# A change to a kernel

A Trainium2 kernel in raw Bass. Each change is traced through the code before it is run; then its result is given, and at the end why.

## The inputs

From the reference program:

~~~python
D_MODEL = 1024
BATCH = 1
SEQ = 256
DEPTH = 2
D_MIX = D_MODEL
RET_HEADS = 4
RET_HEAD_DIM = 128
RET_WIDTH = RET_HEADS * RET_HEAD_DIM
RET_CHUNK = 128
GDN_HEADS = 4
GDN_HEAD_DIM = 128
GDN_WIDTH = GDN_HEADS * GDN_HEAD_DIM
GDN_CHUNK = 64
CONV_K = 5
D_FF = 2816
MEM_LEN = 256
XATTN_HEADS = 4
XATTN_HEAD_DIM = D_MODEL // XATTN_HEADS
ROPE_BASE = 10000.0
NORM_EPS = 1e-6
N_SUBLAYERS = 4
IN_COLS = 4 * RET_WIDTH + 4 * GDN_WIDTH + 4 * GDN_HEADS
IN_SPLITS = (RET_WIDTH, 2 * RET_WIDTH, 3 * RET_WIDTH, 4 * RET_WIDTH,
             4 * RET_WIDTH + 3 * GDN_WIDTH, 4 * RET_WIDTH + 4 * GDN_WIDTH,
             4 * RET_WIDTH + 4 * GDN_WIDTH + 2 * GDN_HEADS)
DEPTH_2 = 1
SSM_EXPAND = 2
SSM_D_INNER = SSM_EXPAND * D_MODEL
SSM_HEAD_DIM = 64
SSM_N_HEADS = SSM_D_INNER // SSM_HEAD_DIM
SSM_N_GROUPS = 4
SSM_D_STATE = 128
SSM_CONV = 4
SSM_CHUNK = 128
SSM_CONV_DIM = SSM_D_INNER + 2 * SSM_N_GROUPS * SSM_D_STATE
ATT_HEAD_DIM = 128
ATT_HEADS_PER_GROUP = 4
def setup_inputs(seed=0):
    out = dict(first_inputs(seed))
    for name, value in second_inputs(seed + 1).items():
        if name != "x":
            out[name + "_2"] = value
    return out
def setup_inputs(seed=0):
    import zlib
    import numpy as np
    out = dict(_drawn_inputs(seed))
    spreads = {}
    factors = {'gdn_norm': 3.676,
     'norm_mix_2': 3.123,
     'b_gate_2': 22.393,
     'conv_b_2': 8.0,
     'd_skip_2': 30.528,
     'ssm_norm_2': 5.119,
     'norm_ffn_2': 3.335}
    for name, (base, spread) in spreads.items():
        noise = np.random.default_rng([zlib.crc32(name.encode()), seed]).standard_normal(out[name].shape)
        drawn = base * np.exp(spread * noise) if base else spread * noise
        out[name] = __import__('jax').numpy.asarray(drawn.astype(out[name].dtype))
    for name, factor in factors.items():
        out[name] = (out[name] * factor).astype(out[name].dtype)
    return out
~~~

## The kernel

This version passes the check below. Parts that the changes do not touch are left out, as marked.

~~~python
from contextlib import ExitStack
import numpy as np
import concourse.bass as bass
from concourse import mybir
F32 = mybir.dt.float32
F32R = mybir.dt.float32r
I32 = mybir.dt.int32
AF = mybir.ActivationFunctionType
ALU = mybir.AluOpType
AX = mybir.AxisListType.X
P = 128
SEQ = 256
NT = SEQ // P
D = 1024
KT = D // P
# ... lines 16 to 20 left out
UNIT = 2048
RING = 4
LAND = 5
# ... lines 24 to 52 left out
    direction, half = (i % 32) // 4 % 2, i % 2
# ... lines 54 to 80 left out
    half = np.arange(64, dtype=np.float32)
# ... lines 82 to 85 left out
class Prog:
    def __init__(self, eng):
        self.e, self.n = eng, {}
    def count(self, name, k=1):
        self.n[name] = self.n.get(name, 0) + k
        return self.n[name]
    def skip(self, name, k=1):
        self.n[name] = self.n.get(name, 0) + k
    def value(self, name, value):
        return value
def build(nc, a, out):
    ctx = ExitStack()
    with ctx:
# ... lines 99 to 104 left out
        sems = Sems()
        whi = [sb(f"whi{i}", [P, UNIT], F32R) for i in range(RING)]
        land0 = nc.sbuf_base
        sb("landing", [P, LAND * UNIT])
        raw = [nc.alloc_sbuf_tensor_at(f"raw{i}", [P, UNIT], F32, offset=land0 + 4 * UNIT * i) for i in range(LAND)]
        wlo = [nc.alloc_sbuf_tensor_at(f"wlo{i}", [P, UNIT], F32R, offset=land0 + 4 * UNIT * i) for i in range(LAND)]
        x = sb("x", [P, NT, D])
        u_base = nc.sbuf_base
        sb("u_region", [P, 4096])
        uT_parts = nc.alloc_sbuf_tensor_at("uT", [P, 2, KT, SEQ], F32R, offset=u_base)
        uT = [uT_parts[:, i] for i in range(2)]
# ... lines 116 to 122 left out
        rows = sb("rows", [P, 3, D])
# ... lines 124 to 127 left out
        st = sb("st", [P, 64])
        A = 15616
        arena_base = nc.sbuf_base
        arena = sb("arena", [P, A])
        psum = ctx.enter_context(nc.psum_tensor("bank", [P, 8, 512], F32))
        bank = [psum[:, i] for i in range(8)]
# ... lines 134 to 137 left out
        def view(off, *dims):
            n = int(np.prod(dims))
            v = arena[:, off:off + n]
            if len(dims) == 2:
                return v.rearrange("p (a b) -> p a b", a=dims[0])
            if len(dims) == 3:
# ... lines 144 to 149 stand in the diff
        def h_slot(c, i):
            return h_last[i][:, :, :] if c == CH - 1 else hT[i][:, 2 * (c % 2):2 * (c % 2) + 2, :]
        def chunk_banks(c):
# ... lines 153 to 159 left out
        ub = view(6192, NT, D)
        tmpn = view(8240, NT, D)
        junk = view(10288, D)
        memx = view(11312, NT, D)
# ... lines 164 to 168 left out
        osb = view(9264, NT, D)
# ... lines 170 to 207 left out
        run = sb("run", [P, 2, SEQ], F32R)
# ... lines 209 to 221 left out
        ysb = view(13568, NT, D)
# ... lines 223 to 227 left out
        def seen(t):
            return slice(t * P, t * P + (t + 1) * P)
# ... lines 230 to 252 left out
            return b[:, dr * P:(dr + 1) * P].rearrange("p (n s) -> p n s", s=1 << l)
        block = ctx.enter_context(nc.Block())
        @block.sync
# ... lines 256 to 265 stand in the diff
            sp.dma_start(lvl_f32, a["lvl"]).then_inc(sems["lvl_in"], 16)
            for n in range(3, N_UNITS):
                if n >= LAND:
                    sp.wait_ge(sems["unit_done"], n - LAND + 1)
                sp.dma_start(raw[n % LAND][:], a["w"][n]).then_inc(sems[f"raw_landed{n % LAND}"], 16)
            for t in range(NT):
                sp.wait_ge(sems["out_ready"], t + 1)
                sp.dma_start(out[0, t * P:(t + 1) * P, :], x[:, t, :]).then_inc(sems["stored"], 16)
            sp.wait_ge(sems["stored"], 16 * NT)
        @block.gpsimd
        def _(pool):
            p = Prog(pool)
            def masks_of(l):
                for h in range(HEADS):
# ... lines 280 to 285 left out
                    pool.tensor_tensor(LM[h].rearrange("p (a b) d -> p a b d", a=2), LT[h].rearrange("p (a b) d -> p a b d", a=2),
                                       m[:, :, None, :].to_broadcast((P, 2, 2, P)), ALU.mult).then_inc(sems["level"], 1)
            def score_masks():
                for h in range(HEADS):
                    pool.wait_ge(sems["pt_raw"], p.count("pt_raw"))
                    pool.tensor_tensor(PT[h], PT[h], msk4[:, :, :], ALU.mult).then_inc(sems["pt_masked"], 1)
# ... lines 292 to 297 stand in the diff
                                           ALU.subtract)
                r.then_inc(sems["w_lo"], 1)
                if n == 8:
# ... lines 301 to 316 left out
        def _(act):
            p = Prog(act)
            state = {"split": 0, "row": 0}
            def fn(o, i, f, **k):
                return act.activation(o, i, f, **k)
            def split(k=1):
                for _ in range(k):
                    n = state["split"]
                    if n >= N_UNITS:
                        return
                    s, b = n % RING, n % LAND
                    act.wait_ge(sems[f"raw_landed{b}"], p.count(f"raw_landed{b}", 16))
                    if n >= RING:
                        act.wait_ge(sems["unit_done"], p.value("unit_done", n - RING + 1))
                    fn(whi[s][:], raw[b][:], AF.Copy).then_inc(sems["w_hi"], 1)
                    state["split"] += 1
            def split_to(u):
                split(max(0, min(u + RING, N_UNITS) - state["split"]))
# ... lines 335 to 342 stand in the diff
            def root(o, i, n, eps=None):
                act.drain()
                return fn(o, i, AF.Sqrt, scale=1.0 / n, bias=st[:, 60:61] if eps is None else eps)
            def sum_root(t, c0, n, eps, ready, done, source):
                for h in range(2):
                    ready(h)
                    r = fn(junk[:, h * 512:(h + 1) * 512], source(h), AF.Square,
                           accum_out=st[:, c0 + 2 * h + t:c0 + 2 * h + t + 1])
                    if done == "rms_post":
                        r.then_inc(sems["squared"], 1)
                    act.drain()
                    if h == 0:
                        fn(st[:, c0 + 4 + t:c0 + 5 + t], st[:, c0 + t:c0 + t + 1], AF.Identity, scale=1.0 / n, bias=eps)
                fn(st[:, c0 + 6 + t:c0 + 7 + t], st[:, c0 + 2 + t:c0 + 3 + t], AF.Sqrt, scale=1.0 / n,
                   bias=st[:, c0 + 4 + t:c0 + 5 + t]).then_inc(sems[done], 1)
            def post_root(t, half, last):
# ... lines 359 to 363 left out
                sum_root(t, 40, D * half * half, st[:, 60:61] if half == 1.0 else st[:, 61:62],
                         rows_ready, "rms_post", lambda h: bank[2 * t + h][:, :])
            def pre_root(t):
                def x_ready(h):
                    b = 2 * t + h
# ... lines 369 to 378 stand in the diff
                    act.wait_ge(sems[f"act_bank{b}"], p.count(f"act_bank{b}"))
                    fn(uT[0][:, 4 * h:4 * h + 4, t * P:(t + 1) * P], bank[b][:, :].rearrange("p (a b) -> p a b", a=4), AF.Copy)\
                        .then_inc(sems["u_hi"], 1)
            def boundary(half, last):
# ... lines 383 to 385 left out
                split()
                u_hi(0)
# ... lines 388 to 390 left out
                split()
                u_hi(1)
                split()
            def hi_parts(dst, banks, n0=0):
                for n, b in enumerate(banks, n0):
                    act.wait_ge(sems[f"act_bank{b}"], p.count(f"act_bank{b}"))
                    fn(dst[0][:, 2 * n:2 * n + 2, :], bank[b][:, :].rearrange("p (a b) -> p a b", a=2), AF.Copy)\
                        .then_inc(sems["hi_part"], 1)
            def ffn(u0, memory=False, late=None):
                for c in range(CH):
                    if c in (0, CH - 1):
                        chunk_by_token(u0, c)
                    else:
                        chunk_by_rows(u0, c, memory)
                        if c < CH - 2:
                            split()
                    if memory and c == 1:
                        memory_roots()
                    if c == 4 and memory:
                        row()
                    if c == CH - 3 and late:
                        late()
            def chunk_by_token(u0, c):
# ... lines 414 to 428 left out
                fn(h_slot(c, 0), bank[b[0]][:, :].rearrange("p (a b) -> p a b", a=2), AF.Copy).then_inc(sems["h_hi"], 1)
# ... lines 430 to 433 left out
            def chunk_by_rows(u0, c, memory):
                act.wait_ge(sems["unit_done"], u0 + 3 * c)
                fn(gate_low, halves(4, 1), AF.Copy).then_inc(sems["gate_low"], 1)
# ... lines 437 to 443 left out
                fn(up_low, halves(6, 1), AF.Copy).then_inc(sems["up_low"], 1)
                if memory and c in (4, 5):
                    memory_hi(c - 4, 4)
                split()
                act.wait_ge(sems["h_sum"], p.count("h_sum"))
                fn(h_slot(c, 0), halves(6, 0), AF.Copy).then_inc(sems["h_hi"], 1)
            row()
            act.wait_ge(sems["eps_set"], p.count("eps_set"))
            root_table()
            def rotary_tables():
# ... lines 454 to 457 left out
                fn(cosT[:, :], cosT[:, :], AF.Square)
                act.drain()
                fn(cosT[:, :], cosT[:, :], AF.Copy, scale=-2.0, bias=1.0).then_inc(sems["trig"], 1)
            def memory_roots():
                act.wait_ge(sems["mem_in"], p.count("mem_in", 16))
                for t in range(NT):
                    fn(junk[:, :], memx[:, t, :], AF.Square, accum_out=st[:, t:t + 1])
                    root(st[:, t:t + 1], st[:, t:t + 1], D).then_inc(sems["mem_rms"], 1)
            def memory_scaled(t, b0):
                act.wait_ge(sems["mem_recip"], p.count("mem_recip"))
                for h in range(2):
                    fn(bank[b0 + h][:, :], memx[:, t, h * 512:(h + 1) * 512], AF.Identity, scale=st[:, t:t + 1])\
                        .then_inc(sems["mem_raw"], 1)
            def memory_hi(t, b0):
                for h in range(2):
                    b = b0 + h
                    act.wait_ge(sems[f"act_bank{b}"], p.count(f"act_bank{b}"))
                    fn(mT[0][:, 4 * h:4 * h + 4, t * P:(t + 1) * P], bank[b][:, :].rearrange("p (a b) -> p a b", a=4), AF.Copy)\
                        .then_inc(sems["mem_hi"], 1)
            for L in range(DEPTH):
# ... lines 478 to 487 stand in the diff
                    boundary(0.5, base - 1)
                row()
                act.dma_start(memx, a["mem"]).then_inc(sems["mem_in"], 16)
                row()
                if L == 0:
                    row()
# ... lines 494 to 496 left out
                row()
                row()
                m0 = base + FFN_UNITS
                def tok_out(j, b):
# ... lines 501 to 506 left out
                    if j < 2:
                        fn(rv[:, j, :], bank[b][:, :], AF.Copy).then_inc(sems["tok_out"], 1)
# ... lines 509 to 512 left out
                if L == 0:
                    act.wait_ge(sems["cst_in"], p.count("cst_in", 16))
                    fn(sel[:, :], cst[:, C_SEL:C_SEL + 32], AF.Copy)
                fn(ab[0], small[:, S_AB:S_AB + P], AF.Copy).then_inc(sems["ab_hi"], 1)
# ... lines 517 to 521 left out
                def conv_out(g):
                    act.wait_ge(sems["conv"], p.count("conv", 2))
                    r = fn(cout[:, 4 * g:4 * g + 4, :], cout[:, 4 * g:4 * g + 4, :], AF.Silu)
                    if g < 2:
                        act.drain()
                        fn(sq[:, 4 * g:4 * g + 4, :], cout[:, 4 * g:4 * g + 4, :], AF.Square).then_inc(sems["squares"], 1)
# ... lines 528 to 555 left out
                def swap(j):
# ... lines 557 to 562 left out
                    fn(sw[j % 2][64:128], bv[0:64], AF.Copy).then_inc(sems["swapped"], 1)
# ... lines 564 to 570 left out
                fn(run[0:8, :, :], bank[4][0:8, :].rearrange("p (a b) -> p a b", a=2), AF.Copy).then_inc(sems["run_hi"], 1)
# ... lines 572 to 609 left out
                for t in range(NT):
                    act.wait_ge(sems["ret_centered"], p.count("ret_centered"))
                    for h in range(HEADS):
                        fn(rt[t].rearrange("p a b -> p (a b)")[:, h * P:(h + 1) * P], bank[3 + t][:, h * P:(h + 1) * P], AF.Square,
                           accum_out=st[:, 12 + 4 * t + h:13 + 4 * t + h])
                root(st[:, 12:20], st[:, 12:20], P).then_inc(sems["ret_rms"], 1)
                for j in range(4):
                    b = product_bank[j]
                    act.wait_ge(sems[f"act_bank{b}"], p.count(f"act_bank{b}"))
                    fn((ktok if j < 2 else vtok)[:, j % 2, :], bank[b][:, :], AF.Copy).then_inc(sems[f"act_read{b}"], 1)
# ... lines 620 to 632 left out
                for h in range(HEADS):
                    b = step_bank(4, h)
                    act.wait_ge(sems["gdn_out"], p.count("gdn_out"))
                    for t in range(NT):
                        fn(rt[t].rearrange("p a b -> p (a b)")[:, h * P:(h + 1) * P], bank[b][:, t * P:(t + 1) * P], AF.Square,
                           accum_out=st[:, 20 + 4 * t + h:21 + 4 * t + h])
                root(st[:, 20:28], st[:, 20:28], P).then_inc(sems["gdn_rms"], 1)
# ... lines 640 to 685 left out
                for t in range(NT):
# ... lines 687 to 690 left out
                    fn(qtok_pair[:, :, t, :], bank[t][:, :].rearrange("p (a b) -> p a b", a=2), AF.Copy).then_inc(sems["q_tok"], 1)
# ... lines 692 to 735 left out
            fn(wdt[0], small[:, Z_WD:Z_WD + 256], AF.Copy).then_inc(sems["wdt_hi"], 1)
# ... lines 737 to 745 left out
            def conv_silu(g, part):
                act.wait_ge(sems["conv"], p.count("conv", 1 if part else 2))
# ... lines 748 to 768 left out
            fn(run_ssm[0:32, :], bank[7][0:32, 0:SEQ], AF.Copy).then_inc(sems["run_hi"], 1)
# ... lines 770 to 775 left out
            def y_roots(g):
                for t in range(NT):
                    act.wait_ge(sems["y_raw"], p.count("y_raw"))
                    fn(junk2, ysb[:, t, (g % 2) * 512:(g % 2 + 1) * 512], AF.Square, accum_out=st[:, 10 + t:11 + t])
                    root(st[:, 10 + t:11 + t], st[:, 10 + t:11 + t], 512).then_inc(sems["y_rms"], 1)
            conv_silu(0, 1)
            for g in range(SSM_GROUPS):
# ... lines 783 to 790 left out
                fn(Ssb, bank[0][:, :], AF.Copy).then_inc(sems["act_read0"], 1)
# ... lines 792 to 813 left out
            def swap(pr, j):
# ... lines 815 to 820 left out
                fn(sw2[j % 2][64:128], bv[0:64], AF.Copy).then_inc(sems["swapped"], 1)
                split_to(u + 1)
            def value_out(pr, g):
                u = att0 + 9 * pr + 6 + g
                act.wait_ge(sems["unit_done"], p.value("unit_done", u + 1))
                fn(va[:, g], half2((6, 7, 6)[g]), AF.Copy).then_inc(sems["tok_out"], 1)
                split_to(u + 1)
            def gate_out(j):
# ... lines 829 to 831 left out
                fn(sw2[0], halves(b, 1), AF.Copy).then_inc(sems["gate_low"], 1)
# ... lines 833 to 838 left out
            def exponentials(hh):
                for g in range(3):
                    act.wait_ge(sems["att_max"], p.count("att_max"))
                    for t in range(NT):
                        c = 2 * g + t
                        fn(Pb[hh][:, g, seen(t)], Pb[hh][:, g, seen(t)], AF.Exp, scale=-1.0, bias=gat[:, hh, c:c + 1],
                           accum_out=gat[:, hh, c + 6:c + 7])
# ... lines 846 to 852 left out
            def probs_out():
                for g in range(3):
                    b = (6, 7, 0)[g]
                    act.wait_ge(sems[f"act_bank{b}"], p.count(f"act_bank{b}"))
                    fn(PTb[:, g], bank[b][:, 0:384], AF.Copy).then_inc(sems["probs_T"], 1)
            def head_out(pr, hh):
                act.wait_ge(sems["act_bank3"], p.count("act_bank3"))
                fn(hT[0][:, 2 * pr + hh, :], bank[3][:, 0:SEQ], AF.Copy).then_inc(sems["hi_part"], 1)
# ... lines 861 to 891 left out
            p.skip("rotated", 2)
            split_to(b2 + 46)
            hi_parts(uT, (0, 3, 6, 7))
            for c in range(4):
# ... lines 896 to 898 left out
                fn(sw2[c % 2], halves(4 + 2 * (c % 2), 1), AF.Copy).then_inc(sems["mix_low"], 1)
                split_to(u + 2)
            for n in range(4):
# ... lines 902 to 904 left out
                fn(uT[0][:, 2 * n:2 * n + 2, :], half2(4 + n), AF.Copy).then_inc(sems["hi_part"], 1)
# ... lines 906 to 908 left out
            row()
# ... lines 910 to 913 left out
        def _(dve):
            p = Prog(dve)
            state = {"row": 0}
            tt, ts, stt = dve.tensor_tensor, dve.tensor_scalar, dve.scalar_tensor_tensor
            def use_row():
                r = state["row"]
                state["row"] += 1
                dve.wait_ge(sems[f"row_landed{r % 3}"], p.count(f"row_landed{r % 3}", 16))
                return rows[:, r % 3, :]
            def pre_scale(t, w):
                r = st[:, 54 + t:55 + t]
                dve.wait_ge(sems["rms_pre"], p.count("rms_pre"))
                dve.reciprocal(r, r)
                dve.drain()
# ... lines 928 to 933 stand in the diff
                o = (slice(None), slice(4 * h, 4 * h + 4), slice(t * P, (t + 1) * P))
                tt(uT[1][o], bank[b][:, :].rearrange("p (a b) -> p a b", a=4), uT[0][o].bitcast(F32), ALU.subtract)\
                    .then_inc(sems[f"dve_read{b}"], 1)
# ... lines 937 to 941 left out
            def post_recip(t):
                r = st[:, 46 + t:47 + t]
                dve.wait_ge(sems["rms_post"], p.count("rms_post"))
                dve.reciprocal(r, r)
                dve.drain()
            def post_add(t, h):
                c = slice(h * 512, (h + 1) * 512)
                stt(x[:, t, c], bank[2 * t + h][:, :], st[:, 46 + t:47 + t], x[:, t, c], ALU.mult, ALU.add)\
                    .then_inc(sems[f"x_part{2 * t + h}"], 1)
            def row_add(t, h, last):
                c = slice(h * 512, (h + 1) * 512)
# ... lines 953 to 957 left out
            def boundary():
                w_post, w_pre = use_row(), use_row()
# ... lines 960 to 963 left out
                pre_scale(0, w_pre)
# ... lines 965 to 970 left out
                pre_scale(1, w_pre)
# ... lines 972 to 974 left out
            def lo_parts(dst, banks, n0=0):
                for n, b in enumerate(banks, n0):
                    dve.wait_ge(sems["hi_part"], p.count("hi_part"))
                    k = slice(2 * n, 2 * n + 2)
                    tt(dst[1][:, k, :], bank[b][:, :].rearrange("p (a b) -> p a b", a=2), dst[0][:, k, :].bitcast(F32),
                       ALU.subtract).then_inc(sems[f"dve_read{b}"], 1)
# ... lines 981 to 988 left out
            def chunk_by_token(c):
                q = c % 2
                b = chunk_banks(c)
                for t in range(NT):
                    dve.wait_ge(sems["silu_gate"], p.count("silu_gate"))
                    k = slice(t * 256, (t + 1) * 256)
                    tt(h_tok[q][:, k], sg[q][:, k], bank[b[t]][:, 256:512], ALU.mult).then_inc(sems["ff_product"], 1)
                dve.wait_ge(sems["h_hi"], p.count("h_hi"))
                tt(h_slot(c, 1), bank[b[0]][:, :].rearrange("p (a b) -> p a b", a=2), h_slot(c, 0).bitcast(F32),
                   ALU.subtract).then_inc(sems["h_lo"], 1)
            def chunk_by_rows(c, memory, tables):
# ... lines 1000 to 1012 left out
                    memory_lo(c - 4, 4)
                dve.wait_ge(sems["h_hi"], p.count("h_hi"))
                tt(h_slot(c, 1), up, h_slot(c, 0).bitcast(F32), ALU.subtract).then_inc(sems["h_lo"], 1)
# ... lines 1016 to 1021 stand in the diff
                dve.wait_ge(sems["pos_in"], p.count("pos_in", 16))
                dve.drain()
                raw_angle, raw_turns = bank[4][:, 0:SEQ], bank[4][:, SEQ:2 * SEQ]
# ... lines 1025 to 1030 left out
                ts(turns, raw_turns, 12582912.0, None, ALU.subtract)
# ... lines 1032 to 1035 left out
                for c in (c1, c2, c3):
                    stt(raw_angle, turns, -c, raw_angle, ALU.mult, ALU.add)
# ... lines 1038 to 1041 left out
            def memory_recip():
                mem_row[0] = use_row()
                for t in range(NT):
                    dve.wait_ge(sems["mem_rms"], p.count("mem_rms"))
                    dve.reciprocal(st[:, t:t + 1], st[:, t:t + 1]).then_inc(sems["mem_recip"], 1)
            def memory_weigh(t, b0):
                for h in range(2):
                    k = slice(h * 512, (h + 1) * 512)
                    dve.wait_ge(sems["mem_raw"], p.count("mem_raw"))
                    tt(ub[:, t, k], bank[b0 + h][:, :], mem_row[0][:, k], ALU.mult).then_inc(sems["mem_u"], 1)
            def memory_lo(t, b0):
                for h in range(2):
                    o = (slice(None), slice(4 * h, 4 * h + 4), slice(t * P, (t + 1) * P))
                    dve.wait_ge(sems["mem_hi"], p.count("mem_hi"))
                    tt(mT[1][o], bank[b0 + h][:, :].rearrange("p (a b) -> p a b", a=4), mT[0][o].bitcast(F32), ALU.subtract)\
                        .then_inc(sems[f"dve_read{b0 + h}"], 1)
# ... lines 1058 to 1068 stand in the diff
                    boundary()
                ffn(True, None if L else rotary_angles)
                if L == 0:
# ... lines 1072 to 1078 left out
                tt(ab[1], small[:, S_AB:S_AB + P], ab[0].bitcast(F32), ALU.subtract).then_inc(sems["ab_lo"], 1)
                rel = cst[:, C_REL:C_REL + 512].rearrange("p (a b) -> p a b", a=2)
                for h in range(HEADS):
# ... lines 1082 to 1084 left out
                    tt(dret[h], dret[h], sw[h % 2], ALU.subtract).then_inc(sems["ret_arg"], 1)
                    dve.drain()
                def convolve(j):
                    dve.wait_ge(sems["center_tap"], p.count("center_tap"))
                    for k in (0, 1, 3, 4):
                        n0, n1 = max(0, 2 - k), min(SEQ, SEQ + 2 - k)
                        for i in range(2):
                            o = cout[:, 2 * j + i, n0:n1]
                            r = stt(o, bank[2 + j][:, i * SEQ + n0 + k - 2:i * SEQ + n1 + k - 2], cv[:, 2 * j + i, k:k + 1], o,
# ... lines 1094 to 1097 left out
                def rotate(j):
# ... lines 1099 to 1101 left out
                    tt(bv, bv, cosT[:, None, :].to_broadcast((P, 2, SEQ)), ALU.mult)
                    tt(sw[j % 2], sw[j % 2], sinT[:, None, :].to_broadcast((P, 2, SEQ)), ALU.mult)
# ... lines 1104 to 1185 left out
                tt(gat[:, :, 40:48], bc[:, :, 8:16], gat[:, :, 24:32], ALU.subtract).then_inc(sems["dve_read2"], 1)
# ... lines 1187 to 1325 left out
                def softmax_x(h):
# ... lines 1327 to 1333 left out
                    dve.reciprocal(den, den).then_inc(sems["xden"], 1)
                def head_lo_x(h):
                    dve.wait_ge(sems["hi_part"], p.count("hi_part"))
                    tt(uT[1][:, 2 * h:2 * h + 2, :], bank[4 + h][:, :].rearrange("p (a b) -> p a b", a=2),
                       uT[0][:, 2 * h:2 * h + 2, :].bitcast(F32), ALU.subtract).then_inc(sems[f"dve_read{4 + h}"], 1)
# ... lines 1339 to 1355 left out
            tt(wdt[1], small[:, Z_WD:Z_WD + 256], wdt[0].bitcast(F32), ALU.subtract).then_inc(sems["wdt_lo"], 1)
# ... lines 1357 to 1391 left out
            for g in range(SSM_GROUPS):
                if g == 0:
# ... lines 1394 to 1403 left out
                    tt(gs[:, :, 128:160], bc[:, :, 32:64], gs[:, :, 64:96], ALU.subtract).then_inc(sems["dve_read1"], 1)
# ... lines 1405 to 1493 left out
            for pr in range(2):
# ... lines 1495 to 1512 left out
                tt(by_pattern(gat[:, :, 24:30]), by_pattern(gat[:, :, 18:24]), top[:, :, None, :].to_broadcast((P, 2, 3, 2)),
                   ALU.subtract).then_inc(sems["lse_rel"], 1)
# ... lines 1515 to 1557 left out
            for half in range(2):
# ... lines 1559 to 1565 left out
                for n in pair:
                    dve.wait_ge(sems["hi_part"], p.count("hi_part"))
                    k = slice(2 * n, 2 * n + 2)
                    tt(uT[1][:, k, :], half2(4 + n), uT[0][:, k, :].bitcast(F32), ALU.subtract).then_inc(sems["mixed_lo"], 1)
# ... lines 1570 to 1586 left out
            for t in range(NT):
                r = st[:, 54 + t:55 + t]
                dve.wait_ge(sems["rms_pre"], p.count("rms_pre"))
                dve.reciprocal(r, r)
                dve.drain()
                stt(x[:, t, :], x[:, t, :], r, w, ALU.mult, ALU.mult).then_inc(sems["out_ready"], 1)
        @block.tensor
        def _(pe):
            p = Prog(pe)
            state = {"unit": 0, "ffn": 0}
# ... lines 1597 to 1607 left out
            def unit():
                n = state["unit"]
                pe.wait_ge(sems["w_lo"], p.count("w_lo"))
                state["unit"] += 1
                return whi[n % RING], wlo[n % LAND]
            def proj_T(b, reader, src, wait=False, between=None):
# ... lines 1614 to 1617 left out
                w = unit()
                for j in range(2):
                    for k in range(KT):
                        c = slice(k * 256 + j * P, k * 256 + (j + 1) * P)
                        r = mm3(bank[b][:, j * SEQ:(j + 1) * SEQ], (w[0][:, c], w[1][:, c]),
                                (src[0][:, k, :], src[1][:, k, :]), k == 0, k == KT - 1)
# ... lines 1624 to 1641 stand in the diff
                w = unit()
                for t in range(NT):
                    for k in range(KT):
                        c = slice(k * 256, (k + 1) * 256)
                        tk = slice(t * P, (t + 1) * P)
# ... lines 1647 to 1649 left out
            def half_rows(w, src, k0, t, h, first=False, last=False):
                for k in range(2):
                    c = slice(k * D + h * 512, k * D + (h + 1) * 512)
                    tk = slice(t * P, (t + 1) * P)
                    r = mm3(bank[2 * t + h][:, :], (src[0][:, k0 + k, tk], src[1][:, k0 + k, tk]),
                            (w[0][:, c], w[1][:, c]), first and k == 0, last and k == 1)
                return r
            def proj_rows(src, k0, first=False):
                w = unit()
                for t in range(NT):
                    for h in range(2):
                        if first:
                            acquire(2 * t + h, f"x_part{2 * t + h}")
                        r = half_rows(w, src, k0, t, h, first)
                r.then_inc(sems["unit_done"], 1)
            def last_rows(parts, ready, follow=True):
                w = []
                for t in range(NT):
                    for j, (src, k0) in enumerate(parts):
                        if t == 0:
                            ready[j]()
                            w.append(unit())
# ... lines 1672 to 1680 left out
            def u_transposes(t):
                for h in range(2):
                    b = 4 + 2 * t + h
                    pe.wait_ge(sems["u_ready"], p.count("u_ready"))
                    acquire(b, "dve")
                    for k in range(4):
                        f = (4 * h + k) * P
                        r = pe.transpose(bank[b][:, k * P:(k + 1) * P], ub[:, t, f:f + P], ident)
                    r.then_inc(sems[f"act_bank{b}"], 1)
            def pair_half(w, b, src, t, half):
                tk = slice(t * P, (t + 1) * P)
                for k in range(4):
                    c = slice(k * 512, (k + 1) * 512)
# ... lines 1694 to 1696 left out
            def pair_unit(banks, src, half, readers=None):
                w = unit()
# ... lines 1699 to 1708 left out
            def hi_phase(w, b, t, half, late=False):
                pe.wait_ge(sems["u_hi"], p.count("u_hi"))
                for k in range(4):
                    c = slice(k * 512, (k + 1) * 512)
                    u = uT[0][:, 4 * half + k, t * P:(t + 1) * P]
# ... lines 1714 to 1719 stand in the diff
                    r = pe.matmul(bank[b][:, :], uT[0][:, 4 * half + k, t * P:(t + 1) * P], w[1][:, k * 512:(k + 1) * 512],
                                  start=False, stop=final and half == 1 and k == 3)
                return r
# ... lines 1723 to 1727 left out
                    r = pe.matmul(bank[b][:, :], uT[1][:, 4 * half + k, t * P:(t + 1) * P], w[0][:, k * 512:(k + 1) * 512],
                                  start=False, stop=half == 1 and k == 3 and not late)
                return r
# ... lines 1731 to 1746 stand in the diff
                    weights_lo_phase(wb, a, 0, 1).then_inc(sems["tok_half"], 1)
                else:
                    wa = unit()
                    acquire(a, readers[0])
                    hi_phase(wa, a, 0, 0)
                    lo_phase(wa, a, 0, 0)
                    m = state["unit"]
                    state["unit"] += 1
                    wb = whi[m % RING], wlo[m % LAND]
                    pe.wait_ge(sems["w_hi"], m + 1)
                    hi_phase(wb, a, 0, 1, True)
                    weights_lo_phase(wb, a, 0, 1, False)
                    lo_phase(wb, a, 0, 1).then_inc(sems["tok_half"], 1)
                    u_transposes(1)
                    acquire(b, readers[1])
                    hi_phase(wa, b, 1, 0)
                    lo_phase(wa, b, 1, 0).then_inc(sems["unit_done"], 1)
                hi_phase(wb, b, 1, 1)
                lo_phase(wb, b, 1, 1).then_inc(sems["unit_done"], 1)
# ... lines 1766 to 1780 left out
            def memory_transposes(t, b0):
                pe.wait_ge(sems["mem_u"], p.count("mem_u", 2))
                for h in range(2):
# ... lines 1784 to 1787 left out
                    r.then_inc(sems[f"act_bank{b0 + h}"], 1)
            def ffn(memory=False):
# ... lines 1790 to 1804 left out
                p.skip("silu_gate", 2)
                for c in range(1, CH):
# ... lines 1807 to 1815 left out
                    if c == CH - 1:
                        pair_unit(chunk_banks(c), uT, 0)
                        pair_unit(chunk_banks(c), uT, 1)
                        p.skip("silu_gate", 2)
                        continue
# ... lines 1821 to 1838 left out
                    h_transposes(CH - 1, 1)
                    h_ready()
                last_rows(((hT, 0), (hT, 2), (h_last, 0)), (h_ready, last_chunk, h_ready), state["unit"] < N_UNITS - 3)
# ... lines 1842 to 1848 stand in the diff
                    pe.wait_ge(sems["cst_in"], 16)
                first_pair((0, 1), ("tok_out", "tok_out"))
                for j in range(2):
# ... lines 1852 to 1854 left out
                for k in range(KT):
                    c = slice(k * 16, (k + 1) * 16)
# ... lines 1857 to 1867 left out
                for j in range(4):
# ... lines 1869 to 1871 left out
                    pe.matmul(bank[2 + j][:, :], ones, arena[:, 512 * j:512 * (j + 1)], start=True, stop=True)\
# ... lines 1873 to 2033 left out
                for h in range(HEADS):
                    b0, b = step_bank(0, h), step_bank(1, h)
                    pe.wait_ge(sems[f"dve_read{b0}"], p.count(f"dve_read{b0}"))
# ... lines 2037 to 2043 left out
                for h in range(HEADS):
                    b0, b = step_bank(1, h), step_bank(2, h)
                    pe.wait_ge(sems[f"act_read{b0}"], p.count(f"act_read{b0}"))
# ... lines 2047 to 2063 left out
                for h in range(HEADS):
                    b0, b = step_bank(3, h), step_bank(4, h)
                    pe.wait_ge(sems[f"dve_read{b0}"], p.count(f"dve_read{b0}"))
# ... lines 2067 to 2341 left out
def pack(v):
# ... lines 2343 to 2396 left out
    rows = []
# ... lines 2398 to 2454 left out
    return run(nc, [arrays], core_ids=[0]).results[0]["out"]
~~~

## The check

Each version is built for the chip and then run in the instruction-level simulator with its race detector on. The run must end, and the outputs must be finite and agree with the reference within bounds. A version can fail by a data race, a semaphore race, a deadlock, NaN or inf, wrong values, a read of memory that it has not written, or a refusal by the build. The simulator fills memory that was never written with NaN and refuses most reads of bytes that still belong to an earlier tile. The race detector takes semaphore waits and drains, with what follows from them, as order. Queue order serves between TensorE's matmuls and transposes, except in the row-tile case below; on another engine it does not order a compute instruction's write after an earlier compute instruction's read, whatever the distance. It also counts as data races, when nothing orders them, two engines on one PSUM bank and 32-partition quadrant, reads included; two matmuls from different row tiles of one tiling mode into one bank and quadrant; and two Pool instructions in which different Q7 cores both read or both write the same 16 partitions, the cores being counted from each operand's start partition. A wait on an engine's compute instruction covers its earlier compute instructions. Most reads of SBUF or PSUM bytes last written under another tensor's name are refused, padding included.

## Change 1, to the kernel above

~~~diff
--- before.py
+++ after.py
@@ -144,6 +144,7 @@
                 return v.rearrange("p (a b c) -> p a b c", a=dims[0], b=dims[1])
             return v
         sg = [view(0 + 512 * i, 512) for i in range(2)]
+        one_row = arena[0:1, 0:P]
         h_tok = [view(1024 + 512 * i, 512) for i in range(2)]
         h_last = [nc.alloc_sbuf_tensor_at(("h_last_hi", "h_last_lo")[i], [P, 2, SEQ], F32R, offset=arena_base + 4 * (3072 + 512 * i))
                   for i in range(2)]
@@ -256,10 +257,13 @@
         def _(sp):
             p = Prog(sp)
             sp.dma_start(x[:, 0, :], a["x"][:, 0, :]).then_inc(sems["x_in0"], 16)
-            sp.dma_start(raw[0][:], a["w"][0]).then_inc(sems["raw_landed0"], 16)
             sp.dma_start(cst[:, 0:P], a["cst"][:, 0:P]).then_inc(sems["ident_in"], 16)
-            sp.dma_start(raw[1][:], a["w"][1]).then_inc(sems["raw_landed1"], 16)
-            sp.dma_start(x[:, 1, :], a["x"][:, 1, :]).then_inc(sems["x_in1"], 16)
+            for n in range(2):
+                for half in range(2):
+                    k = slice(half * UNIT // 2, (half + 1) * UNIT // 2)
+                    sp.dma_start(raw[n][:, k], a["w"][n][:, k]).then_inc(sems[f"raw_landed{n}"], 16)
+                if n == 0:
+                    sp.dma_start(x[:, 1, :], a["x"][:, 1, :]).then_inc(sems["x_in1"], 16)
             sp.dma_start(raw[2][:], a["w"][2]).then_inc(sems["raw_landed2"], 16)
             sp.dma_start(cst[:, P:], a["cst"][:, P:]).then_inc(sems["cst_in"], 16)
             sp.dma_start(posi, a["pos"].to_broadcast((P, SEQ))).then_inc(sems["pos_in"], 16)
@@ -292,6 +296,8 @@
             mix0 = [L * LAYER_UNITS + FFN_UNITS for L in range(DEPTH)]
             for n in range(N_UNITS):
                 pool.wait_ge(sems["w_hi"], p.count("w_hi"))
+                if n == 0:
+                    continue
                 for c in range(0, UNIT, UNIT // 4):
                     k = slice(c, c + UNIT // 4)
                     r = pool.tensor_tensor(wlo[n % LAND][:, k], raw[n % LAND][:, k], whi[n % RING][:, k].bitcast(F32),
@@ -335,8 +341,11 @@
             def row():
                 r = state["row"]
                 if r < N_ROWS:
-                    act.dma_start(rows[:, r % 3, :], a["rows"][r:r + 1, :].to_broadcast((P, D)))\
-                        .then_inc(sems[f"row_landed{r % 3}"], 16)
+                    if r == 0:
+                        act.dma_start(rows[0:1, 0, :], a["rows"][0:1, :]).then_inc(sems["row_landed0"], 16)
+                    else:
+                        act.dma_start(rows[:, r % 3, :], a["rows"][r:r + 1, :].to_broadcast((P, D)))\
+                            .then_inc(sems[f"row_landed{r % 3}"], 16)
                 state["row"] += 1
             def root_table():
                 fn(st[:, 62:63], st[:, 60:61], AF.Sqrt)
@@ -369,10 +378,15 @@
                     act.wait_ge(sems[f"x_part{b}"], p.count(f"x_part{b}"))
                 sum_root(t, 48, D, st[:, 60:61], x_ready, "rms_pre", lambda h: x[:, t, h * 512:(h + 1) * 512])
             def first_root(t):
-                def x_ready(h):
-                    if h == 0:
-                        act.wait_ge(sems[f"x_in{t}"], 16)
-                sum_root(t, 48, D, st[:, 60:61], x_ready, "rms_pre", lambda h: x[:, t, h * 512:(h + 1) * 512])
+                act.wait_ge(sems[f"x_in{t}"], 16)
+                fn(junk, x[:, t, :], AF.Square, accum_out=st[:, 48 + t:49 + t])
+                root(st[:, 54 + t:55 + t], st[:, 48 + t:49 + t], D).then_inc(sems["rms_pre"], 1)
+            def first_split(n):
+                for half in range(2):
+                    k = slice(half * UNIT // 2, (half + 1) * UNIT // 2)
+                    act.wait_ge(sems[f"raw_landed{n}"], p.count(f"raw_landed{n}", 16))
+                    fn(whi[n][:, k], raw[n][:, k], AF.Copy).then_inc(sems[("w_hi_half", "w_hi")[half]], 1)
+                state["split"] += 1
             def u_hi(t):
                 for h in range(2):
                     b = 4 + 2 * t + h
@@ -478,10 +492,10 @@
                 base = L * LAYER_UNITS
                 if L == 0:
                     first_root(0)
-                    split()
+                    first_split(0)
                     u_hi(0)
-                    split()
                     first_root(1)
+                    first_split(1)
                     u_hi(1)
                     split(2)
                 else:
@@ -928,6 +942,20 @@
                 for h in range(2):
                     c = slice(h * 512, (h + 1) * 512)
                     stt(ub[:, t, c], x[:, t, c], r, w[:, c], ALU.mult, ALU.mult).then_inc(sems["u_ready"], 1)
+            def first_scale(t):
+                r = st[:, 54 + t:55 + t]
+                dve.wait_ge(sems["rms_pre"], p.count("rms_pre"))
+                dve.reciprocal(r, r)
+                dve.drain()
+                for h in range(2):
+                    c = slice(h * 512, (h + 1) * 512)
+                    stt(ub[:, t, c], bank[2 + h][:, :], r, x[:, t, c], ALU.mult, ALU.mult).then_inc(sems["u_ready"], 1)
+            def first_lo(half):
+                dve.wait_ge(sems[("w_hi_half", "w_hi")[half]], 1)
+                for c in range(half * UNIT // 2, (half + 1) * UNIT // 2, UNIT // 4):
+                    k = slice(c, c + UNIT // 4)
+                    r = tt(wlo[0][:, k], raw[0][:, k], whi[0][:, k].bitcast(F32), ALU.subtract)
+                r.then_inc(sems["first_lo"], 1)
             def u_lo(t, h):
                 b = 4 + 2 * t + h
                 dve.wait_ge(sems["u_hi"], p.count("u_hi"))
@@ -1016,6 +1044,7 @@
             dve.memset(st[:, 60:61], EPS)
             dve.memset(st[:, 61:62], 4 * EPS)
             dve.memset(run[:, :, :].bitcast(F32), 0.0)
+            dve.memset(one_row, 1.0)
             dve.memset(st[:, 0:60], 0.0).then_inc(sems["eps_set"], 1)
             def rotary_angles():
                 dve.wait_ge(sems["cst_in"], p.count("cst_in", 16))
@@ -1058,11 +1087,15 @@
             for L in range(DEPTH):
                 base = L * LAYER_UNITS
                 if L == 0:
-                    w = use_row()
-                    pre_scale(0, w)
+                    state["row"] += 1
+                    p.skip("row_landed0", 16)
+                    dve.wait_ge(sems["first_row"], 1)
+                    first_scale(0)
+                    first_lo(0)
                     u_lo(0, 0)
                     u_lo(0, 1)
-                    pre_scale(1, w)
+                    first_lo(1)
+                    first_scale(1)
                     u_lo(1, 0)
                     u_lo(1, 1)
                 else:
@@ -1624,18 +1657,23 @@
                     if between and j == 0:
                         between()
                 r.then_inc(sems["unit_done"], 1)
-            def by_rows(b, w, j, parts, start=True, stop=True):
+            def by_rows(b, w, j, parts, start=True, stop=True, low_waited=True):
                 both = bank[b].rearrange("p (a b) -> p a b", a=2)
                 tiles = [slice(k * 256 + j * P, k * 256 + (j + 1) * P) for k in range(KT)]
                 for k, c in enumerate(tiles):
                     pe.matmul(both, w[0][:, c], parts[:, :, k, :], start=start and k == 0, stop=False)
+                if not low_waited:
+                    pe.wait_ge(sems["w_lo"], p.count("w_lo"))
                 for k, c in enumerate(tiles):
                     r = pe.matmul(both[:, 0], w[1][:, c], parts[:, 0, k, :], start=False, stop=stop and k == KT - 1)
                 return r
             def rows_unit(b0):
-                w = unit()
+                n = state["unit"]
+                state["unit"] += 1
+                w = whi[n % RING], wlo[n % LAND]
+                pe.wait_ge(sems["w_hi"], n + 1)
                 for j in range(2):
-                    r = by_rows(b0 + j, w, j, uT_parts)
+                    r = by_rows(b0 + j, w, j, uT_parts, low_waited=j == 1)
                 r.then_inc(sems["unit_done"], 1)
             def proj_tok(b, reader, src):
                 acquire(b, reader)
@@ -1714,6 +1752,10 @@
                     pe.matmul(bank[b][:, :], u, w[0][:, c], start=half == 0 and k == 0, stop=False)
                     if not late:
                         pe.matmul(bank[b][:, :], u, w[1][:, c], start=False, stop=False)
+            def part_phase(w, part, b, t, half, ks):
+                for k in ks:
+                    pe.matmul(bank[b][:, :], uT[0][:, 4 * half + k, t * P:(t + 1) * P], w[part][:, k * 512:(k + 1) * 512],
+                              start=part == 0 and half == 0 and k == 0, stop=False)
             def weights_lo_phase(w, b, t, half, final=True):
                 pe.wait_ge(sems["w_lo"], p.count("w_lo"))
                 for k in range(4):
@@ -1731,16 +1773,26 @@
             def first_pair(banks, readers):
                 a, b = banks
                 if state["unit"] == 0:
+                    pe.wait_ge(sems["ident_in"], 16)
                     u_transposes(0)
                     wa, wb = (whi[0], wlo[0]), (whi[1], wlo[1])
                     state["unit"] = 2
+                    pe.wait_ge(sems["u_hi"], p.count("u_hi"))
+                    pe.wait_ge(sems["w_hi_half"], 1)
+                    part_phase(wa, 0, a, 0, 0, (0, 1))
                     pe.wait_ge(sems["w_hi"], 1)
-                    hi_phase(wa, a, 0, 0, True)
+                    part_phase(wa, 0, a, 0, 0, (2, 3))
+                    pe.wait_ge(sems["first_lo"], 1)
+                    part_phase(wa, 1, a, 0, 0, (0, 1))
                     lo_phase(wa, a, 0, 0, True)
+                    pe.wait_ge(sems["u_hi"], p.count("u_hi"))
+                    pe.wait_ge(sems["w_hi_half"], 2)
+                    part_phase(wb, 0, a, 0, 1, (0, 1))
+                    pe.wait_ge(sems["first_lo"], 2)
+                    part_phase(wa, 1, a, 0, 0, (2, 3))
                     pe.wait_ge(sems["w_hi"], 2)
-                    hi_phase(wb, a, 0, 1, True)
+                    part_phase(wb, 0, a, 0, 1, (2, 3))
                     lo_phase(wb, a, 0, 1, True)
-                    weights_lo_phase(wa, a, 0, 0)
                     u_transposes(1)
                     hi_phase(wa, b, 1, 0)
                     lo_phase(wa, b, 1, 0).then_inc(sems["unit_done"], 1)
@@ -1842,7 +1894,16 @@
             def part_ready(b):
                 pe.wait_ge(sems[f"dve_read{b}"], p.count(f"dve_read{b}"))
                 del last_reader[b]
-            pe.wait_ge(sems["ident_in"], 16)
+            def idle_products(n):
+                for _ in range(n):
+                    pe.matmul(bank[1][:, :], run[:, 0, 0:P], run[:, :, :], start=True, stop=True)
+            pe.wait_ge(sems["eps_set"], 1)
+            idle_products(3)
+            pe.wait_ge(sems["row_landed0"], 16)
+            for h in range(2):
+                r = pe.matmul(bank[2 + h][:, :], one_row, rows[0:1, 0, h * 512:(h + 1) * 512], start=True, stop=True)
+            r.then_inc(sems["first_row"], 1)
+            idle_products(3)
             for L in range(DEPTH):
                 ffn(True)
                 if L == 0:
~~~

### Trace

1. Diff inventory.
   - `one_row = arena[0:1, 0:P]`: one partition, 128 fp32, the first bytes of `sg[0]`.
   - SP: units 0 and 1 each load as two halves of 1024 columns, both incrementing `raw_landed{n}`. `x[:, 1, :]` now goes between them.
   - Pool: unit 0 is skipped after its `w_hi` wait, so no `w_lo` increment for it.
   - ACT `row()`: row 0 lands in partition 0 only.
   - ACT: `first_root` is one full-row square. `first_split(n)` does halves, with `w_hi_half` then `w_hi`. The layer-0 order changes.
   - DVE: `first_scale` reads banks 2 and 3. `first_lo` writes `wlo[0]` and increments `first_lo`. There is also a memset of `one_row`, and a new layer-0 order.
   - PE: `by_rows`/`rows_unit` wait for `w_lo` late. New `part_phase` and a rewritten `first_pair`. Six idle products go to bank 1. Two K=1 products go to banks 2 and 3, with `first_row`.

2. Halved loads. For n = 0, SP runs `sp.dma_start(raw[n][:, k], a["w"][n][:, k]).then_inc(sems[f"raw_landed{n}"], 16)` with k = 0:1024, then k = 1024:2048. No wait separates them, so both can be in flight on `raw_landed0`. Unit 1 does the same on `raw_landed1`.
   - ACT in `first_split(0)`, half 0, waits for `p.count("raw_landed0", 16)` = 16 and reads `raw[0][:, 0:1024]`. Half 1 waits for 32.
   - Can 16 be reached without the first DMA being complete? The Trainium skill's DMA page says a DMA's 16 is made of increments from engines that finish independently. It also says two in-flight DMAs sharing a semaphore can fill each other's count, and that completion is not FIFO per issuing engine.
   - For example, 10 increments of the first and 6 of the second give 16. ACT could then read columns 0:1024 on partitions that have not landed.
   - Does a later line order the pair? SP's only nearby items are more `dma_start` calls, and ACT has only that one wait before the read. Nothing closes it. The wait for 32 is a complete total and is sound, but the wait for 16 is not.

3. Contrast with the loads for n ≥ 3. Unit 5 reuses slot 0 only after `sp.wait_ge(sems["unit_done"], 1)`, which follows PE's use of unit 0. Hence increments 33..48 on `raw_landed0` never overlap the first pair. ACT's count there is 48, matching two halves plus one full load. The fault is confined to the first halves of units 0 and 1.

4. `w_lo` counts. Pool now gives its first `w_lo` for unit 1. PE used to take count 1 in `weights_lo_phase(wa, a, 0, 0)`, which is removed from this path. `weights_lo_phase(wb, a, 0, 1)` now takes count 1, which is unit 1. Unit 2 takes 2, so both sides have shifted by one.
   - In `rows_unit`, j = 0 has `low_waited=False` and counts once; j = 1 does not count. The total per unit stays one. The high part is covered by `pe.wait_ge(sems["w_hi"], n + 1)`.

5. Unit 0's low part. DVE `first_lo(0)` waits for `w_hi_half` ≥ 1, then handles columns 0:512 and 512:1024. `first_lo(1)` waits for `w_hi` ≥ 1, then handles the rest.
   - ACT has read `raw[0]` by each of those increments, so writing the aliased `wlo[0]` follows that read.
   - PE reads `w[1]` k = 0, 1 (columns 0:1024) after `first_lo` 1, and k = 2, 3 after `first_lo` 2.
   - The reload of slot 0 and the rewrite of `whi[0]` both need `unit_done`, which PE raises after these waits.

6. Could the new PE order deadlock? ACT does root 0, split 0, `u_hi(0)`, root 1, split 1, `u_hi(1)`.
   - PE transposes token tile 0 once `u_ready` arrives, letting `u_hi(0)` proceed. DVE `first_lo(0)` needs only ACT's split 0, and `u_lo(0, *)` needs `u_hi(0)`.
   - `w_hi_half` ≥ 2 comes from split 1, which needs only input DMAs and root 1. `first_scale(1)` supplies tile 1's `u_ready`. `u_hi` is counted 1 and 2 for bank a, then 3 and 4 for bank b. There is no cycle.

7. Products per bank a: the high part of unit 0 is k = 0, 1 then 2, 3, with start only at k = 0. The low-weight part of unit 0 covers all four k, and `lo_phase` uses `uT[1]`. Unit 1 gets the same, with its low part from `weights_lo_phase(wb, ...)`. Every term appears once.

8. The row broadcast. `one_row` is set to 1.0 before `dve.memset(st[:, 0:60], 0.0).then_inc(sems["eps_set"], 1)`, and PE waits for `eps_set` ≥ 1. `rows[0:1, 0, ...]` is covered by `row_landed0` ≥ 16, where only one DMA is outstanding as far as the printed rows show.
   - Each product is K = 1, M = 128, N = 512, fp32 into one bank, which is legal. DVE waits for `first_row` before reading banks 2 and 3, and its `stt` has a single PSUM input.
   - DVE skips count 16 and `state["row"]`, so later rows line up.
   - `chunk_banks` is left out, so whether bank a or b equals 2 or 3 while `first_scale(1)` reads cannot be settled here.

9. Idle products read `run`, zeroed before `eps_set`, and overwrite bank 1 with start and stop set. The later start on a real group replaces that data. `one_row` is overwritten by ACT's `sg[0]` only after gate products, which follow PE's read.

10. `first_root` writes all of `junk`, then `root` drains before the Sqrt reads `st[:, 48 + t]`. DVE's reciprocal waits for `rms_pre` and drains. Banks 2 and 3 hold the weight and x is the third operand, so the product is x·r·w as before.

11. Weighing. The counts, arithmetic and wait cycle appear sound. The unclosed fault is step 2: a wait for 16 on a semaphore that two unordered DMAs both raise. It is met at ACT's first weight split, before nearly everything else. It is a wait that different increments can meet; stale data would be its consequence. The forecast is a semaphore race.

Verdict before the run: it fails with a semaphore race (chance of passing: 7 in 100).

### Result

The version failed with a semaphore race.

~~~text
SemaphoreRace: Activation (I-2235) waits for semaphore $102 raw_landed0 >= 16, which can be met by SP (I-73) (incremented it to 16) and also by SP (I-74) (incremented it to 32): on hardware the wait may pass after either.
~~~

## Trying a fix

Step 2 found this fault: I-73 and I-74 are likely SP's two halves of unit 0, and I-2235 the first half's wait in `first_split(0)` on `raw_landed0 >= 16`. Unit 1 repeats it on `raw_landed1`; each first half needs its own semaphore.

~~~diff
--- before.py
+++ after.py
@@ -262,5 +262,6 @@
                 for half in range(2):
                     k = slice(half * UNIT // 2, (half + 1) * UNIT // 2)
-                    sp.dma_start(raw[n][:, k], a["w"][n][:, k]).then_inc(sems[f"raw_landed{n}"], 16)
+                    landed = (f"raw_half{n}", f"raw_landed{n}")[half]
+                    sp.dma_start(raw[n][:, k], a["w"][n][:, k]).then_inc(sems[landed], 16)
                 if n == 0:
                     sp.dma_start(x[:, 1, :], a["x"][:, 1, :]).then_inc(sems["x_in1"], 16)
@@ -385,5 +386,6 @@
                 for half in range(2):
                     k = slice(half * UNIT // 2, (half + 1) * UNIT // 2)
-                    act.wait_ge(sems[f"raw_landed{n}"], p.count(f"raw_landed{n}", 16))
+                    landed = (f"raw_half{n}", f"raw_landed{n}")[half]
+                    act.wait_ge(sems[landed], p.count(landed, 16))
                     fn(whi[n][:, k], raw[n][:, k], AF.Copy).then_inc(sems[("w_hi_half", "w_hi")[half]], 1)
                 state["split"] += 1
~~~

Each half's wait for 16 now has one DMA to meet it. `raw_landed0` and `raw_landed1` again gain 16 per unit, so units 5 and 6 wait for 32 through `p.count`, and their loads follow `unit_done`. Two names are added to `sems`, which likely makes them on demand, as for `first_lo`. The main risk is a hidden fault around banks 2 and 3, whose other users are partly left out; it seems small. Chance of passing: 85 in 100.

The patched version passed the check.

The run confirms that the check passes with one DMA behind each first-half wait; the patched version was not run on a chip. The patch cures the fault and gives up no overlap, for two more semaphores. Waiting for 32 before the first half would also do, but would give up its early split. That `sems` makes new names on demand was a guess at left-out lines; the build took both names.

## Why change 1 failed

The deciding rule is on the Trainium skill's DMA page: a DMA's 16 is the sum of increments from engines that finish independently, so with two DMAs in flight on one semaphore only their full total tells what has landed. Here the increments of the second half, which the wait for 16 does not count, are ordered neither after that wait nor after the increments of the first half. Before the change each unit had one DMA, and the next on its semaphore followed `unit_done`. By that page a chip could copy bytes that have not landed.

The trace in hindsight. The trace forecast the right fault, and step 2 decided it. One phrase there is false: "ACT has only that one wait before the read". ACT also waits for `eps_set` and for `x_in0` ≥ 16 earlier; neither covers `raw[0]`, so the finding stands.

Step 6 is wrong that split 1 "needs only input DMAs and root 1". ACT runs `u_hi(0)` before it, which waits for PE's transposes of token tile 0. PE issues those before its wait for `w_hi_half` ≥ 2, so there is still no cycle. The step also says that `first_lo(0)` needs only ACT's split 0, but DVE first waits for `first_row` and, in `first_scale(0)`, for `rms_pre`. Of DVE's work these two need only what comes up to `eps_set`, so they close no cycle either.

Step 8's doubt about banks 2 and 3 and step 9's claim about `sg[0]` rested on left-out lines. The patched version keeps that code and passed, so the check found no fault there; this says nothing of the chip.

To carry over. When a wait counts only part of what its semaphore gains, as after one load is split into several DMAs, check that every increment outside the count is ordered after the wait or after the increments that it counts. Two DMAs in flight together on one semaphore are not so ordered: give the part consumed early its own semaphore, or hold the later DMA back.
